# A change to a kernel

A Trainium2 kernel in raw Bass. Each change is traced through the code before it is run; then its result is given, and at the end why.

## The inputs

From the reference program:

~~~python
D_MODEL = 1024
BATCH = 1
SEQ = 256
DEPTH = 2
GRID_W = 64
MEM_LEN = 256
HEAD_DIM = 64
DA_HEADS = 4
DA_VDIM = 2 * HEAD_DIM
DA_QK = DA_HEADS * 2 * HEAD_DIM
DA_V = DA_HEADS * DA_VDIM
Q_BLOCK = 128
NA_HEADS = 8
NA_W = NA_HEADS * HEAD_DIM
NA_WIN_ROWS = 8
NA_WIN_COLS = 16
NA_QCOLS = 16
NA_KCOLS = 32
SC_W = 512
SC_K = 3
N_BRANCH = 3
BRANCH_W = 512
IN_SPLITS = (DA_QK, DA_QK, DA_V, NA_W, NA_W, NA_W, SC_W, SC_W, SC_W, N_BRANCH * D_MODEL)
IN_COLS = 7680
XA_HEADS = 4
XA_DIM = D_MODEL // XA_HEADS
D_FF = 2816
FFN_K = 3
ROPE_THETA = 10000.0
LN_EPS = 1e-5
D_MIX = D_MODEL
GLA_HEADS = 4
GLA_DK = 64
GLA_DV = 128
GLA_QK = GLA_HEADS * GLA_DK
GLA_WIDTH = GLA_HEADS * GLA_DV
GLA_LOWRANK = 16
GLA_TAU = 16.0
GLA_CHUNK = 64
SSD_HEADS = 8
SSD_HEADDIM = 64
SSD_WIDTH = SSD_HEADS * SSD_HEADDIM
SSD_GROUPS = 2
SSD_STATE = 64
SSD_BC = SSD_GROUPS * SSD_STATE
SSD_CONV = 4
SSD_CONV_DIM = SSD_WIDTH + 2 * SSD_BC
SSD_CHUNK = 128
D_FF_2 = 3584
N_EXPERTS = 8
TOP_K = 2
EPS = 1e-6
def setup_inputs(seed=0):
    out = dict(first_inputs(seed))
    for name, value in second_inputs(seed + 1).items():
        if name != "x":
            out[name + "_2"] = value
    return out
def setup_inputs(seed=0):
    import zlib
    import numpy as np
    out = dict(_drawn_inputs(seed))
    spreads = {}
    factors = {'lam_q1': 3.766,
     'lam_q2': 4.191,
     'lam_k2': 5.825,
     'subln_g': 8.0,
     'rpb': 8.0,
     'ffn_conv_b': 7.385,
     'norm1_w_2': 3.745,
     'gla_a_b_2': 5.076,
     'gla_norm_w_2': 8.0,
     'conv_b_2': 6.269,
     'ssd_norm_w_2': 26.762,
     'norm2_w_2': 3.473,
     'final_norm_w_2': 23.072,
     'd_skip_2': 30.057}
    for name, (base, spread) in spreads.items():
        noise = np.random.default_rng([zlib.crc32(name.encode()), seed]).standard_normal(out[name].shape)
        drawn = base * np.exp(spread * noise) if base else spread * noise
        out[name] = __import__('jax').numpy.asarray(drawn.astype(out[name].dtype))
    for name, factor in factors.items():
        out[name] = (out[name] * factor).astype(out[name].dtype)
    return out
~~~

## The kernel

This version passes the check below. Parts that the changes do not touch are left out, as marked.

~~~python
import math
from contextlib import ExitStack, contextmanager
import numpy as np
import concourse.bass as bass
from concourse import mybir
F32 = mybir.dt.float32
F32R = mybir.dt.float32r
ALU = mybir.AluOpType
ACT = mybir.ActivationFunctionType
AX = mybir.AxisListType
P = 128
TOK = 256
D = 1024
KD = D // P
DEPTH = 2
ALPHA = (2.0 * DEPTH) ** 0.25
SLOTS = 9
CH = 2048
# ... lines 19 to 21 left out
EC = 896
ETILES = EC // P
# ... lines 24 to 35 left out
NARROW = 40
POOL_LOW = range(3, 14)
DT_AT = 32
class Follow:
    def __init__(self, eng, own, given=()):
        self.eng, self.own, self.last = eng, own, own
        self.here, self.followed = {s.name: 1 for s in given}, set()
    def now(self, sem):
        return self.here.get(sem.name, 0)
    def bump(self, sem, by=1):
        self.followed.add(sem.name)
        self.here[sem.name] = self.here.get(sem.name, 0) + by
    def next(self, sem, by=1):
        self.bump(sem, by)
        return self.now(sem)
    def count(self, sem):
        self.last = sem if sem is not None else self.own
        self.bump(self.last)
        return self.last
    @contextmanager
    def trip(self, per):
        start = dict(self.here)
        yield
        wrong = {s: self.here.get(s, 0) - start.get(s, 0) for s in set(self.here) | set(per)
                 if s in self.followed and per.get(s, 0) != self.here.get(s, 0) - start.get(s, 0)}
        if wrong:
            BAD.append((per, wrong))
        for s in set(per) - self.followed:
            self.here[s] = start.get(s, 0) + per[s]
C_ID, C_ROT, C_COS, C_SIN, C_TRI, C_BAN, C_DIAG, C_WIN, C_HALF, C_EPS1, C_EPS2, C_ONE, C_IOTA = (
    0, 128, 256, 512, 768, 896, 1024, 1152, 1216, 1218, 1219, 1220, 1221)
C_ALL = C_IOTA + P
A_LNG, A_LNB, A_SUB, A_SCW, A_FF, A_LAM0, A_LAM1, A_LAMV = 0, 24, 48, 49, 61, 149, 150, 151
A_ALL = A_LAMV + 256
B_N1, B_N2, B_ADA, B_AB, B_GN, B_CW, B_CB, B_DTB, B_ALOG, B_DS, B_SN = 0, 8, 16, 64, 66, 67, 91, 97, 105, 113, 117
B_ALL = B_SN + 4
LAYER1 = {
# ... lines 73 to 117 left out
def program(nc, io):
    w_in, w_branch, w_mix, xa_q, xa_kv, xa_o, ffn_in, ffn_out = (
        io[n] for n in ("w_in", "w_branch", "w_mix_out", "xa_q", "xa_kv", "xa_o", "ffn_w_in", "ffn_w_out"))
    with ExitStack() as ctx:
# ... lines 122 to 125 left out
        def sem(name):
            return ctx.enter_context(nc.semaphore(name))
        def tiles(ap, k):
            return ap.rearrange("p (k t) -> p k t", k=k)
# ... lines 130 to 137 left out
        merged = tiles(work[:, CH:2 * CH], KD)
        bias = work[:, 0:3072].rearrange("p (h j c) -> p h j c", h=8, j=6)
        memT = sb("memT", KD, TOK)
        kb = sb("kb", 4, TOK)
# ... lines 142 to 145 left out
        scores = sb("scores", 2, 512)
        probs = sb("probs", 2, 512)
        const = sb("const", C_ALL)
# ... lines 149 to 151 left out
        par2 = [par[:, l * B_ALL:(l + 1) * B_ALL] for l in range(DEPTH)]
# ... lines 153 to 172 left out
        with ExitStack() as loads:
            with ExitStack() as twin:
                xs = [in_scope(twin, n, KD, TOK, dt=F32R) for n in ("xs_hi", "xs_lo")]
# ... lines 176 to 185 left out
            with ExitStack() as mixer:
                qa, ka, qb, gb, gc, hc = (in_scope(mixer, n, 4, TOK) for n in ("qa", "ka", "qb", "gb", "gc", "hc"))
# ... lines 188 to 205 left out
        ident = const[:, C_ID:C_ID + P]
# ... lines 207 to 209 left out
        eps1, eps2, one = (const[:, c:c + 1] for c in (C_EPS1, C_EPS2, C_ONE))
        banks = ctx.enter_context(nc.psum_tensor("bank", [P, 8, 512], F32))
        bank = [banks[:, b, :] for b in range(8)]
        alr = scores[:, 1, 0:TOK]
# ... lines 214 to 216 left out
        ktok = [hc[:, 2 * m:2 * m + 2, :] for m in range(2)]
        att = flat[:, 4096:5120].rearrange("p (a h t) -> p a h t", a=2, h=4)
        spare = [[qhalf[a][m][:, :, :].rearrange("p k t -> p (k t)") for m in range(2)] for a in range(2)]
        states = spare[0][0][:, 0:768].rearrange("p (n j v) -> p n j v", n=3, j=2)
        cmg, btok, state = tiles(spare[0][1][:, 0:512], 2), spare[0][1][:, 512:640], spare[1][0][:, 0:512]
# ... lines 222 to 227 stand in the diff
        logit, best, placef, pair = small[:, 0:16], small[:, 16:32], small[:, 32:48], small[:, 48:56]
        htok = work[:, CH:2 * CH].rearrange("p (t d) -> p t d", t=2)
        ye = memT[:, 4:8, :].rearrange("p k t -> p (k t)")
        select, weigh = (tiles(kb[:, i, :], 2) for i in range(2))
        esilu, eact = flat[:, 0:EC], flat[:, 1024:1024 + EC]
        both = tiles(banks[:, 6:8, :].rearrange("p b c -> p (b c)")[:, 0:EC], ETILES)
        back = kb[:, 2, :]
        slots = const[:, C_IOTA:C_IOTA + P]
        w_loaded = [sem(f"w_loaded{s}") for s in range(6)]
        w_used = [sem(f"w_used{s}") for s in range(6)]
        bank_full = [sem(f"bank_full{b}") for b in range(8)]
        bank_free = [sem(f"bank_free{b}") for b in range(8)]
        tensor_step, vector_step, scalar_step, pool_step = (sem(n + "_step") for n in ("tensor", "vector", "scalar", "pool"))
        inputs_in, mem_in, par_in, bias_in, par2_in = (sem(n) for n in ("inputs_in", "mem_in", "par_in", "bias_in", "par2_in"))
# ... lines 242 to 256 left out
        mod_scaled, folded, mods_full, mods_taken = sem("mod_scaled"), sem("folded"), sem("mods_full"), sem("mods_taken")
# ... lines 258 to 260 left out
        product_ready, act_hi_ready = ([sem(f"{n}{i}") for i in range(2)] for n in ("product_ready", "act_hi_ready"))
        part_hi, part_done, gate_silu, turn_ready, turned, eact_hi_ready, eact_ready = (sem(n) for n in (
# ... lines 263 to 271 stand in the diff
            "conv_in", "conv_silu", "dt_ln", "dta_ready", "seg_ready", "seg_exp", "ssd_in", "state_in"))
        back_full, back_free, result_full, result_free, part_taken = (sem(n) for n in (
# ... lines 274 to 278 left out
        free = w_used + bank_free + [result_free, down_done]
# ... lines 280 to 339 left out
        def _(sp):
# ... lines 341 to 345 left out
            def load(pieces, s, loaded=w_loaded, apart=None):
# ... lines 347 to 352 left out
                dst = tiles(ring(s)[:, 0:k * n], k)
# ... lines 354 to 380 left out
            for l in range(DEPTH):
# ... lines 382 to 392 left out
                else:
                    sp.dma_start(router_w[:, :, :], kpn(io["router_w_2"][0])).then_inc(router_in, 16)
                    def experts():
                        for e in range(EXPERTS):
                            for c, (kind, step, i) in enumerate(PARTS):
                                if kind == "down":
                                    part = kpn(wd[0, e, step * EC:(step + 1) * EC, :])[:, 2 * i:min(2 * i + 2, ETILES), :]
                                else:
                                    part = kpn((wg if kind == "gate" else wu)[0, e])[:, 2 * i:2 * i + 2, step * EC:(step + 1) * EC]
# ... lines 402 to 407 left out
        def _(pool):
# ... lines 409 to 419 left out
            pool.wait_ge(windows_out, 16 * DEPTH)
# ... lines 421 to 426 left out
            for l in range(DEPTH):
                with f.trip(LAYERS[l]):
# ... lines 429 to 431 left out
                    pool.dma_start(par[:, :], io["par1"][l]).then_inc(par_in, 16)
                    for side in range(2):
                        for h in range(8):
# ... lines 435 to 437 left out
                            pool.dma_start(bias[64 * side:64 * side + 64, h], src).then_inc(bias_in, 16)
                    pool.wait_ge(mean_ready, f.now(mean_ready) + 2)
                    f.bump(mean_ready, 3)
# ... lines 441 to 443 left out
            f.bump(x_ready)
# ... lines 445 to 450 stand in the diff
                pool.wait_ge(chunk_hi, count + 1)
                pool.wait_ge(chunk_lo, count)
                pool.tensor_tensor(ring_low[:, at, 0:n], ring(at)[:, 0:n], high[:, 0:n].bitcast(F32), ALU.subtract).then_inc(chunk_lo, 1)
# ... lines 454 to 460 left out
            def experts():
                for e in range(EXPERTS):
                    for c, (kind, step, i) in enumerate(PARTS):
# ... lines 464 to 466 left out
                        if c % 4 == 3:
                            pool.wait_ge(part_hi, f.now(part_hi))
                            pool.tensor_tensor(ew_lo[:, h, 0:n], ring(c % 6)[:, 0:n], ew_hi[:, h, 0:n].bitcast(F32),
                                               ALU.subtract).then_inc(w_used[c % 6], 1)
# ... lines 471 to 474 left out
            for q in range(4):
                pool.wait_ge(answer_ready, q + 1)
                pool.dma_start(kpn(io["out"])[:, 2 * q:2 * q + 2, :], yT[:, 2 * q:2 * q + 2, :]).then_inc(out_done, 16)
            pool.wait_ge(out_done, 64)
        @block.tensor
        def _(pe):
            f = Follow(pe, tensor_step, free)
            spent = []
            def mm(out, lhsT, rhs, start, stop, done=None, **kw):
                ins = nc.tensor.matmul(out, lhsT, rhs, start=start, stop=stop, **kw)
                if done is not None:
                    ins.then_inc(f.count(done), 1)
                elif spent:
                    ins.then_inc(f.count(w_used[spent.pop()]), 1)
            def open_bank(b):
                pe.wait_ge(bank_free[b], f.now(bank_free[b]))
                f.bump(bank_free[b])
# ... lines 492 to 500 left out
            def three(b, i, x, k=KD, turned=False, order=None, before=None, mixer=False):
                count, at, high = mixer_place(l, i)[0:3] if mixer else (CHUNKS * l + i, SLOT_OF[i % 4], highs[i % 3])
                pe.wait_ge(chunk_lo, count + 1)
                open_bank(b)
                wh, wl = tiles(high[:, 0:k * CW], k), tiles(ring_low[:, at, 0:k * CW], k)
                order = order or [(p, t, j) for j in range(2) for t in range(k) for p in range(3)]
                released = max(n for n, (p, t, j) in enumerate(order) if p < 2)
                for n, (p, t, j) in enumerate(order):
                    if before is not None:
                        before(p, t, j)
                    w, y, cols, out = wl if p == 2 else wh, x[p == 1], slice(j * P, (j + 1) * P), bank[b][:, j * TOK:(j + 1) * TOK]
                    lhsT, rhs = (y[:, t, cols], w[:, t, :]) if turned else (w[:, t, cols], y[:, t, :])
                    if n == released:
                        nc.tensor.matmul(out, lhsT, rhs, start=False, stop=False, skip_group_check=True).then_inc(chunk_done, 1)
                    else:
                        end = n == len(order) - 1
                        mm(out, lhsT, rhs, n == 0, end, bank_full[b] if end else None, skip_group_check=True)
                spent.append(at)
# ... lines 519 to 541 left out
            def modulation(at, folds, first, full=False):
                for n in folds:
                    for j in range(2):
                        ins = nc.tensor.matmul(bank[at][:, 2 * (n - first) + j:2 * (n - first) + j + 1], fold(n)[:, j * P:(j + 1) * P], one,
# ... lines 546 to 548 left out
            def taken(b):
                pe.wait_ge(bank_free[b], f.now(bank_free[b]))
# ... lines 551 to 786 left out
            for l in range(DEPTH):
                if l == 0:
                    pe.wait_ge(mods_taken, DEPTH)
                    norm_var((4, 6))
                else:
                    modulation(3, range(29, 33), 24)
                    norm_var((0, 2), (0, 8), lambda: modulation(3, range(33, 36), 24, True))
                    pe.wait_ge(mods_taken, DEPTH + 2)
                three_normed(0, 0, mixer=True)
                for b in (1, 2):
                    three(b, b, xs, mixer=True)
                narrow(3)
                three(0, 4, xs, mixer=True)
                pe.wait_ge(rows_ready, l + 1)
# ... lines 801 to 814 stand in the diff
                    mm(bank[5][:, 8 * c:8 * c + 8], tri, dta[:, c, :], True, True)
                mm(bank[5][:, 16:24], ones[:, :], dta[:, 0, :], True, True, bank_full[5])
                for q in range(4):
                    open_bank(q)
                    for i in range(4):
# ... lines 820 to 825 stand in the diff
                    open_bank(2 + t)
                    for j in range(4):
                        ins = nc.tensor.transpose(bank[2 + t][:, j * P:(j + 1) * P], qb[:, j, t * P:(t + 1) * P], ident)
                    ins.then_inc(f.count(bank_full[2 + t]), 1)
                open_bank(1)
                nc.tensor.transpose(bank[1][:, 0:P], ka[:, 0, 0:P], ident).then_inc(f.count(bank_full[1]), 1)
                pe.wait_ge(gla_in, f.next(gla_in))
                open_bank(0)
                for t in range(2):
                    for j in range(2):
                        ins = nc.tensor.transpose(bank[0][:, (2 * t + j) * P:(2 * t + j + 1) * P], ktail[:, j, t * P:(t + 1) * P], ident)
                ins.then_inc(f.count(bank_full[0]), 1)
# ... lines 838 to 843 left out
                open_bank(1)
                for c in range(2):
                    for g in range(2):
                        mm(bank[1][:, (2 * c + g) * P:(2 * c + g + 1) * P], ka[:, 0, c * P:(c + 1) * P], cmg[:, g, c * P:(c + 1) * P],
                           True, True, bank_full[1] if (c, g) == (1, 1) else None)
# ... lines 849 to 856 stand in the diff
                        for m in range(2):
                            h = 2 * j + m
# ... lines 859 to 861 left out
                open_bank(2)
                mm(bank[2][:, :], btok, xw, True, True, bank_full[2])
                three(7, 9, xs, mixer=True)
                taken(5)
# ... lines 866 to 878 left out
                for j in range(2):
                    open_bank(2 + j)
                    for i in range(2):
                        for m in range(2):
                            h = 4 * j + 2 * i + m
                            for c in range(2):
                                out = bank[2 + j][64 * m:64 * m + 64, i * TOK + c * P:i * TOK + (c + 1) * P]
                                mm(out, vb[:, c, h * 64:h * 64 + 64], seg[:, c, h, :], True, c == 0, skip_group_check=True)
# ... lines 887 to 893 stand in the diff
                           normed_sum if (h, t) == (3, 1) else None)
                pe.wait_ge(normed_sq, f.next(normed_sq))
                taken(2)
                for t in range(2):
                    for j in range(4):
                        mm(bank[2][:, t:t + 1], hc[:, j, t * P:(t + 1) * P], ones[:, 0:1], j == 0, j == 3,
# ... lines 900 to 946 left out
                else:
# ... lines 948 to 956 left out
                    for q in range(4):
                        open_bank(4 + q)
                        for i in range(4):
                            ins = nc.tensor.transpose(bank[4 + q][:, i * P:(i + 1) * P],
# ... lines 961 to 977 left out
                    def part(c, k, n):
# ... lines 979 to 990 left out
                    def turn():
                        pe.wait_ge(turn_ready, f.next(turn_ready))
                        for j in range(ETILES):
                            ins = nc.tensor.transpose(both[:, j, :], eact[:, j * P:(j + 1) * P], ident)
# ... lines 995 to 1060 left out
        def _(dve):
# ... lines 1062 to 1064 left out
            def pairs(b):
                return tiles(bank[b][:, :], 2)
            def take(b, dst, src=None):
                dve.wait_ge(bank_full[b], f.next(bank_full[b]))
                v.tensor_copy(dst, pairs(b) if src is None else src).then_inc(f.count(bank_free[b]), 1)
# ... lines 1070 to 1158 left out
            for l in range(DEPTH):
                with f.trip(LAYERS[l]):
# ... lines 1161 to 1308 left out
                    for h in range(4):
                        b, part = 2 + h % 2, slice(2 * h, 2 * h + 2)
# ... lines 1311 to 1326 left out
                    def form(p, i):
# ... lines 1328 to 1339 left out
                        for j in range(2):
                            v.scalar_tensor_tensor(conva[:, p, j, 0:TOK - 1], g[:, j, 1:TOK], ffp[:, 4 * j + 2:4 * j + 3],
                                                   conva[:, p, j, 0:TOK - 1], ALU.mult, ALU.add).then_inc(f.count(conv_ready[p] if j else vector_step), 1)
# ... lines 1343 to 1359 left out
                    if l + 1 < DEPTH:
                        normed(yT, par[:, A_LNG + 16:A_LNG + 24], par[:, A_LNB + 16:A_LNB + 24], xs, behind_inverse)
                    else:
                        normed(yT, par[:, A_LNG + 16:A_LNG + 24], covered=behind_inverse)
            def rms_gain(l, which, done=None):
                v.scalar_tensor_tensor(gain[:, :], mods[:, l, 24 * which + 8:24 * which + 16], 1.0,
                                       par2[l][:, 8 * which:8 * which + 8], ALU.add, ALU.mult).then_inc(f.count(done), 1)
            def add_gated(l, which, n, b, done):
                for i in range(2):
# ... lines 1369 to 1375 stand in the diff
            with_bias(0, 2, 0, 48)
            for l in range(DEPTH):
                p2 = par2[l]
# ... lines 1379 to 1384 left out
                    rms_gain(1, 0)
                    dve.wait_ge(f.last, f.now(f.last))
# ... lines 1387 to 1450 stand in the diff
                    else:
                        cum = cumr[:, q * 512:(q + 1) * 512]
                        take(q, cum, bank[q][:, :])
                        dve.wait_ge(f.last, f.now(f.last))
                    for i in range(4):
                        c, h = q // 2, 4 * (q % 2) + i
                        v.scalar_tensor_tensor(seg[:, c, h, :], cum[:, i * P:(i + 1) * P], cumt[:, 8 * c + h:8 * c + h + 1],
                                               const[:, C_BAN:C_BAN + P], ALU.subtract, ALU.add).then_inc(
                                                   f.count(seg_ready if (q, i) == (3, 3) else bank_free[q] if q < 2 and i == 3 else vector_step), 1)
                dve.wait_ge(cum_exp, f.next(cum_exp))
                grow2, shrink, tail = tiles(probs[:, 1, :], 2), tiles(scores[:, 0, :], 2), tiles(scores[:, 1, :], 2)
                qs = tiles(probs[:, 0, :], 2)
                v.scalar_tensor_tensor(qs, qa[:, 0:2, :], 0.125, grow2, ALU.mult, ALU.mult).then_inc(f.count(vector_step), 1)
                v.tensor_tensor(ke, qa[:, 2:4, :], shrink, ALU.mult).then_inc(f.count(vector_step), 1)
# ... lines 1465 to 1467 left out
                v.tensor_tensor(ktail, qa[:, 2:4, :], tail, ALU.mult).then_inc(f.count(gla_in), 1)
                for t in range(2):
                    dve.wait_ge(bank_full[2 + t], f.next(bank_full[2 + t]))
                    v.tensor_tensor(tiles(vb[:, t, :], 8), tiles(bank[2 + t][:, :], 8),
                                    dt[:, 8 * t:8 * t + 8].rearrange("p (h o) -> p h o", o=1).broadcast_to([P, 8, 64]), ALU.mult).then_inc(f.count(bank_free[2 + t]), 1)
                take(1, btok, bank[1][:, 0:P])
                dve.wait_ge(bank_full[0], f.next(bank_full[0]))
                for m in range(2):
                    v.tensor_scalar(ktok[m], pairs(0), half[m], None, ALU.mult).then_inc(f.count(bank_free[0] if m else vector_step), 1)
                allow = const[:, C_DIAG:C_DIAG + P].bitcast(mybir.dt.uint32)
                for a in range(2):
                    dve.wait_ge(bank_full[2 + a], f.next(bank_full[2 + a]))
                    v.copy_predicated(att[:, a, :, :], spread(allow, 4), tiles(bank[2 + a][:, :], 4)).then_inc(f.count(bank_free[2 + a]), 1)
# ... lines 1481 to 1484 left out
                for c in range(2):
                    for g in range(2):
                        s = seg[:, c, 4 * g:4 * g + 4, :]
                        v.tensor_tensor(s, s, spread(bank[1][:, (2 * c + g) * P:(2 * c + g + 1) * P], 4), ALU.mult).then_inc(f.count(bank_free[1] if (c, g) == (1, 1) else vector_step), 1)
# ... lines 1489 to 1492 left out
                for j in range(2):
                    dve.wait_ge(bank_full[4 + j], f.next(bank_full[4 + j]))
                    for n in range(3):
                        new = bank[4 + j][:, n * P:(n + 1) * P]
                        if n == 0:
                            ins = v.tensor_copy(states[:, 0, j, :], new)
                        else:
                            at = j * TOK + n * 64 + 63
                            ins = v.scalar_tensor_tensor(states[:, n, j, :], states[:, n - 1, j, :], probs[:, 1, at:at + 1], new, ALU.mult, ALU.add)
                        ins.then_inc(f.count(bank_free[4 + j] if n == 2 else vector_step), 1)
                        dve.wait_ge(f.last, f.now(f.last))
                take(2, state, bank[2][:, :])
# ... lines 1505 to 1512 stand in the diff
                        t = 2 * j + i
                        v.scalar_tensor_tensor(merged[:, 4 + t, :], qb[:, t, :], p2[:, B_DS + t:B_DS + t + 1], pairs(2 + j)[:, i, :],
                                               ALU.mult, ALU.add).then_inc(f.count(bank_free[2 + j] if i else vector_step), 1)
                dve.wait_ge(f.last, f.now(f.last))
                dve.wait_ge(gates_in, f.next(gates_in))
                v.tensor_tensor(merged[:, 4:8, :], merged[:, 4:8, :], gc[:, :, :], ALU.mult).then_inc(f.count(vector_step), 1)
                dve.wait_ge(f.last, f.now(f.last))
                v.tensor_tensor(hc[:, :, :], merged[:, 4:8, :], merged[:, 4:8, :], ALU.mult).then_inc(f.count(normed_sq), 1)
# ... lines 1521 to 1523 left out
                for j in range(2):
                    dve.wait_ge(bank_full[4 + j], f.next(bank_full[4 + j]))
                    v.scalar_tensor_tensor(merged[:, 2 * j:2 * j + 2, :], merged[:, 2 * j:2 * j + 2, :], p2[:, B_GN:B_GN + 1], pairs(4 + j),
                                           ALU.mult, ALU.mult).then_inc(f.count(bank_free[4 + j]), 1)
                dve.wait_ge(bank_full[3], f.next(bank_full[3]))
                for j in range(4):
                    ins = v.scalar_tensor_tensor(merged[:, 4 + j, :], merged[:, 4 + j, :], p2[:, B_SN + j:B_SN + j + 1], bank[3][:, 0:TOK],
                                                 ALU.mult, ALU.mult)
                ins.then_inc(f.count(merged_ready), 1)
                dve.wait_ge(f.last, f.now(f.last))
                def out_low(t):
                    dve.wait_ge(src_hi, 12 * DEPTH + 2 * l + (1 if t else 2))
                    hi, lo = (out_hi, out_lo) if t else (xs[0][:, 0:4, :], xs[1][:, 0:4, :])
                    v.tensor_tensor(lo[:, :, :], merged[:, t:t + 4, :], hi[:, :, :].bitcast(F32), ALU.subtract).then_inc(src_lo, 1)
# ... lines 1538 to 1674 left out
        def _(eng):
            f = Follow(eng, scalar_step, free)
            a = nc.scalar
            def take(b, dst, src=None):
                eng.wait_ge(bank_full[b], f.next(bank_full[b]))
                a.copy(dst, tiles(bank[b][:, :], 2) if src is None else src).then_inc(f.count(bank_free[b]), 1)
# ... lines 1681 to 1693 left out
            def mixer_high(l, i):
                count, at, high, n = mixer_place(l, i)
                loads[at] += 32 if i == 3 else 16
                eng.wait_ge(w_loaded[at], loads[at])
                if i >= 3:
                    eng.wait_ge(chunk_done, count - 2)
                elif l:
                    eng.wait_ge(*((folded, 48), (down_done, 33), (ffn_summed, 9))[i])
                else:
                    eng.wait_ge(*((folded, 24), (down_done, 20), (ffn_summed, 5))[i])
                a.copy(high[:, 0:n], ring(at)[:, 0:n]).then_inc(chunk_hi, 1)
# ... lines 1705 to 1780 left out
            for l in range(DEPTH):
                with f.trip(LAYERS[l]):
# ... lines 1783 to 1790 left out
                    for u in range(18):
                        if u < 16:
                            exps(u)
                        for k in fills(u):
                            b, i, c = 6 + k % 2, k % 2, 6 + k
                            if k < 2:
                                eng.wait_ge(bank_full[b], f.next(bank_full[b]))
                                for m in range(2):
                                    a.activation(qhalf[1][m][:, 2 * i:2 * i + 2, :], tiles(bank[b][:, :], 2), ACT.Copy,
                                                 scale=half[m]).then_inc(f.count(bank_free[b] if m else scalar_step), 1)
# ... lines 1801 to 1829 left out
                    def mix_high(n):
                        part = slice(2 * n, 2 * n + 2)
# ... lines 1832 to 1900 left out
            f.bump(x_ready, -1)
            for l in range(DEPTH):
                if l == 0:
                    norm(eps2, xT, x_ready, False, same=True)
# ... lines 1905 to 1920 stand in the diff
                a.activation(scores[:, 0, :], scores[:, 0, :], ACT.Exp, scale=-1.0).then_inc(f.count(scalar_step), 1)
                eng.wait_ge(f.last, f.now(f.last))
                a.activation(dtabs, dtabs, ACT.Ln, bias=one).then_inc(f.count(dt_ln), 1)
                a.activation(scores[:, 0, :], scores[:, 0, :], ACT.Ln, bias=one).then_inc(f.count(decay_ln), 1)
                a.preload_act_table(ACT.Exp)
# ... lines 1926 to 1943 stand in the diff
                a.preload_act_table(ACT.Silu)
                a.activation(gc[:, :, :], gc[:, :, :], ACT.Silu).then_inc(f.count(gates_in), 1)
                take(6, gb[:, 0:2, :])
                eng.wait_ge(f.last, f.now(f.last))
                a.activation(gb[:, 0:2, :], gb[:, 0:2, :], ACT.Silu).then_inc(f.count(gates_in), 1)
                mixer_high(l, 13)
                a.preload_act_table(ACT.Sqrt)
                eng.wait_ge(normed_sum, f.next(normed_sum))
                a.activation(std[:, 4:12], bank[4][:, 0:8], ACT.Sqrt, bias=eps2, scale=1.0 * D // P).then_inc(f.count(normed_std), 1)
                eng.wait_ge(normed_sum, f.next(normed_sum))
                a.activation(std[:, 12:14], bank[2][:, 0:2], ACT.Sqrt, bias=eps2, scale=2.0).then_inc(f.count(normed_std), 1)
                a.preload_act_table(ACT.Silu)
                eng.wait_ge(merged_ready, 2 * l + 1)
                a.copy(out_hi[:, :, :], merged[:, 4:8, :]).then_inc(src_hi, 1)
# ... lines 1958 to 1962 left out
                a.copy(xs[0][:, 0:4, :], merged[:, 0:4, :]).then_inc(src_hi, 1)
# ... lines 1964 to 2025 left out
def constants():
# ... lines 2027 to 2037 left out
    j, i = np.arange(P)[:, None], np.arange(P)[None, :]
    c[:, C_TRI:C_TRI + P] = j <= i
    c[:, C_BAN:C_BAN + P] = np.where(j <= i, 0.0, NEG)
    c[:, C_DIAG:C_DIAG + P] = (j <= i) & (j // 64 == i // 64)
    q, k = np.arange(64)[:, None], np.arange(64)[None, :]
    start = np.clip(q - 8, 0, 48)
    c[:, C_WIN:C_WIN + 64] = np.tile(np.where((k >= start) & (k < start + 16), 0.0, NEG), (2, 1))
    for m in range(2):
        c[64 * m:64 * m + 64, C_HALF + m] = 1.0
    c[:, C_EPS1], c[:, C_EPS2], c[:, C_ONE] = 1e-5, 1e-6, 1.0
    c[:, C_IOTA:C_IOTA + P] = np.arange(1, P + 1)
    return c
def columns(vector):
    v = np.asarray(vector)
    return np.moveaxis(v.reshape(-1, P), 0, 1)
def rows(vector):
    return np.broadcast_to(np.asarray(vector).reshape(1, -1), (P, np.asarray(vector).size))
BIG = ["w_in", "w_branch", "w_mix_out", "xa_q", "xa_kv", "xa_o", "ffn_w_in", "ffn_w_out", "ada_w_2", "w_in_2", "gla_a_w_2",
       "w_out_2", "ffn_w_gate_2", "ffn_w_up_2", "ffn_w_down_2", "router_w_2", "moe_w_gate_2", "moe_w_up_2", "moe_w_down_2"]
def layout(i):
# ... lines 2058 to 2063 stand in the diff
    par1 = np.zeros((DEPTH, P, A_ALL), np.float32)
    par2 = np.zeros((DEPTH, P, B_ALL), np.float32)
    for l in range(DEPTH):
        init = 0.8 - 0.6 * math.exp(-0.3 * l)
        taps = np.concatenate([np.asarray(i["ffn_conv_w"])[l], np.asarray(i["ffn_conv_b"])[l][None]], axis=0)
        par1[l, :, A_LNG:A_LNG + 24] = columns(np.asarray(i["ln_g"])[l])
        par1[l, :, A_LNB:A_LNB + 24] = columns(np.asarray(i["ln_b"])[l])
        par1[l, :, A_SUB:A_SUB + 1] = columns(np.asarray(i["subln_g"])[l])
        par1[l, :, A_SCW:A_SCW + 12] = columns(np.asarray(i["sc_conv_w"])[l])
# ... lines 2073 to 2077 left out
        for at, value in ((B_N1, columns(np.asarray(i["norm1_w_2"])[l])), (B_N2, columns(np.asarray(i["norm2_w_2"])[l])),
                          (B_ADA, columns(np.asarray(i["ada_b_2"])[l])), (B_AB, columns(np.asarray(i["gla_a_b_2"])[l])),
                          (B_GN, columns(np.asarray(i["gla_norm_w_2"])[l])), (B_CW, columns(np.asarray(i["conv_w_2"])[l])),
                          (B_CB, columns(np.asarray(i["conv_b_2"])[l])), (B_DTB, rows(np.asarray(i["dt_bias_2"])[l])),
                          (B_ALOG, rows(np.asarray(i["a_log_2"])[l])),
                          (B_DS, columns(np.repeat(np.asarray(i["d_skip_2"])[l], 64))),
# ... lines 2084 to 2090 left out
def kernel(**inputs):
# ... lines 2092 to 2094 left out
    arrays = layout(inputs)
    io = {n: nc.dram_tensor(f"in_{n}", a.shape, F32, kind="ExternalInput").ap() for n, a in arrays.items()}
    io["out"] = nc.dram_tensor("outT", (D, TOK), F32, kind="ExternalOutput").ap()
    io["windows"] = nc.dram_tensor("windows", (DEPTH, 64, 8, 7, 127), F32, kind="Internal").ap()
# ... lines 2099 to 2101 left out
~~~

## The check

Each version is built for the chip and then run in the instruction-level simulator with its race detector on. The run must end, and the outputs must be finite and agree with the reference within bounds. A version can fail by a data race, a semaphore race, a deadlock, NaN or inf, wrong values, a read of memory that it has not written, or a refusal by the build. The simulator fills memory that was never written with NaN and refuses most reads of bytes that still belong to an earlier tile.

## Change 1, to the kernel above

~~~diff
--- before.py
+++ after.py
@@ -222,6 +222,7 @@
         osq = memT[:, 4:8, :]
         cme = memT[:, 0:4, :].rearrange("p k t -> p (k t)").rearrange("p (h t) -> p h t", h=8)
         cumr, ecum = flat[:, 0:CH], flat[:, 5120:6144]
+        zt = ka[:, 2:4, :]
         seg = flat[:, CH:2 * CH].rearrange("p (c h t) -> p c h t", c=2, h=8)
         xw = kb[:, 0:2, :].rearrange("p k t -> p (k t)")
         dtraw, dtabs, dt, aexp, wtail = (small[:, c:c + n] for c, n in ((0, 16), (16, 16), (32, 16), (48, 8), (56, 8)))
@@ -263,9 +264,9 @@
             "part_hi", "part_done", "gate_silu", "turn_ready", "turned", "eact_hi_ready", "eact_ready"))
         gather_full, gather_hi, gather_free = sem("gather_full"), sem("gather_hi"), sem("gather_free")
         ffn_summed, out_done = sem("ffn_summed"), sem("out_done")
-        rows_ready, router_in = sem("rows_ready"), sem("router_in")
-        alr_ready, decay_in, decay_ln, cum_ready, cum_exp, gla_in = (sem(n) for n in (
-            "alr_ready", "decay_in", "decay_ln", "cum_ready", "cum_exp", "gla_in"))
+        rows_ready, router_in, osq_ready = sem("rows_ready"), sem("router_in"), sem("osq_ready")
+        conv_raw, decay_in, decay_ln, decay_out, cum_ready, cum_exp, gla_in = (sem(n) for n in (
+            "conv_raw", "decay_in", "decay_ln", "decay_out", "cum_ready", "cum_exp", "gla_in"))
         normed_sq, normed_sum, normed_std, normed_inv, dt_in, gates_in = (sem(n) for n in (
             "normed_sq", "normed_sum", "normed_std", "normed_inv", "dt_in", "gates_in"))
         conv_in, conv_silu, dt_ln, dta_ready, seg_ready, seg_exp, ssd_in, state_in = (sem(n) for n in (
@@ -445,6 +446,7 @@
             for l in range(DEPTH):
                 pool.dma_start(par2[l], io["par2"][l]).then_inc(par2_in, 16)
                 pool.dma_start(kb[0:16, 2 + l, :], io["gla_a_w_2"][l]).then_inc(par2_in, 16)
+                pool.dma_start(kb[32:33, 2 + l, :], io["gla_a_b_2"][l]).then_inc(par2_in, 16)
             pool.dma_start(eln[:, 0:8], io["fin"]).then_inc(par2_in, 16)
             def mixer_low(l, i):
                 count, at, high, n = mixer_place(l, i)
@@ -801,14 +803,14 @@
                 for j in range(2):
                     mm(bank[3][:, TOK + 8 * j:TOK + 8 * j + 8], alr[DT_AT:NARROW, j * P:(j + 1) * P], ident[DT_AT:NARROW, DT_AT:NARROW],
                        True, True, bank_full[3] if j else None)
-                three(1, 5, xs, mixer=True)
                 open_bank(2)
-                for j in range(2):
-                    mm(bank[2][:, j * TOK:(j + 1) * TOK], kb[0:16, 2 + l, j * P:(j + 1) * P], alr[0:16, :], True, True,
-                       bank_full[2] if j else None)
-                three(6, 6, xs, turned=True, mixer=True)
+                for t in range(2):
+                    part = bank[2][:, t * TOK:(t + 1) * TOK]
+                    mm(part, alr[0:16, t * P:(t + 1) * P], kb[0:16, 2 + l, :], True, False)
+                    mm(part, one[32:33, :].to_broadcast([1, P]), kb[32:33, 2 + l, :], False, True, bank_full[2] if t else None)
                 if l:
                     modulation(4, range(36, 48), 24, True)
+                three(1, 5, xs, mixer=True)
                 pe.wait_ge(dta_ready, f.next(dta_ready))
                 open_bank(5)
                 for c in range(2):
@@ -820,6 +822,15 @@
                         c, h = q // 2, 4 * (q % 2) + i
                         mm(bank[q][:, i * P:(i + 1) * P], dta[:, c, h:h + 1].to_broadcast([P, P]), tri, True, True,
                            bank_full[q] if i == 3 else None)
+                pe.wait_ge(decay_out, f.next(decay_out))
+                open_bank(4)
+                if l:
+                    pe.wait_ge(mods_taken, 5)
+                for j in range(2):
+                    for t in range(2):
+                        mm(bank[4][:, j * TOK + t * P:j * TOK + (t + 1) * P], zt[:, t, j * P:(j + 1) * P], const[:, C_DIAG:C_DIAG + P],
+                           True, True, bank_full[4] if j and t else None)
+                three(6, 6, xs, turned=True, mixer=True)
                 three(7, 7, xs, turned=True, mixer=True)
                 pe.wait_ge(conv_silu, f.next(conv_silu))
                 for t in range(2):
@@ -849,8 +860,6 @@
                 three(6, 8, xs, mixer=True)
                 taken(0)
                 taken(7)
-                if l:
-                    pe.wait_ge(mods_taken, 5)
                 for j in range(2):
                     open_bank(4 + j)
                     for n in range(3):
@@ -887,7 +896,7 @@
                             mm(out, state[:, h * 64:h * 64 + 64], cme[:, h, :], False, True,
                                bank_full[2 + j] if (i, m) == (1, 1) else None, skip_group_check=True)
                 three(6, 10, xs, mixer=True)
-                pe.wait_ge(normed_sq, f.next(normed_sq))
+                pe.wait_ge(osq_ready, f.next(osq_ready, 2))
                 for h in range(4):
                     for t in range(2):
                         mm(bank[4][:, 2 * h + t:2 * h + t + 1], osq[:, h, t * P:(t + 1) * P], ones[:, 0:1], True, True,
@@ -1369,7 +1378,7 @@
                     k = 2 * n + i
                     v.scalar_tensor_tensor(xT[:, k, :], pairs(b)[:, i, :], mods[:, l, 24 * which + 16 + k:24 * which + 17 + k],
                                            xT[:, k, :], ALU.mult, ALU.add).then_inc(f.count(done if i else vector_step), 1)
-            dve.wait_ge(par2_in, f.next(par2_in, 80))
+            dve.wait_ge(par2_in, f.next(par2_in, 112))
             def with_bias(l, n, at, end):
                 dve.wait_ge(mods_taken, n)
                 v.tensor_tensor(mods[:, l, at:end], mods[:, l, at:end], par2[l][:, B_ADA + at:B_ADA + end], ALU.add).then_inc(f.count(vector_step), 1)
@@ -1387,64 +1396,57 @@
                 if l == 0:
                     rms_gain(0, 0)
                 normed(xT, gain, mods[:, l, 0:8], xs, late_gain if l else None)
-                for c, dst in enumerate([hc[:, 0:2, :], hc[:, 2:4, :], kb[:, 0:2, :]]):
-                    take(c, dst)
-                dve.wait_ge(f.last, f.now(f.last))
+                v.memset(att, 0.0).then_inc(f.count(vector_step), 1)
                 raw = [hc[:, j, :] for j in range(4)] + [kb[:, j, :] for j in range(2)]
                 dst = [qb[:, j, :] for j in range(4)] + [ka[:, j, :] for j in range(2)]
-                for tap in (3, 2, 1, 0):
-                    s = 3 - tap
-                    for j in range(6):
-                        w = p2[:, B_CW + 6 * tap + j:B_CW + 6 * tap + j + 1]
-                        if s == 0:
-                            ins = v.tensor_scalar(dst[j], raw[j], w, p2[:, B_CB + j:B_CB + j + 1], ALU.mult, ALU.add)
-                        else:
-                            ins = v.scalar_tensor_tensor(dst[j][:, s:TOK], raw[j][:, 0:TOK - s], w, dst[j][:, s:TOK], ALU.mult, ALU.add)
-                    ins.then_inc(f.count(conv_in if tap == 0 else vector_step), 1)
-                    if tap == 3:
-                        dve.wait_ge(bank_full[3], f.next(bank_full[3]))
-                        v.tensor_copy(alr[0:NARROW, :], bank[3][0:NARROW, 0:TOK]).then_inc(rows_ready, 1)
-                    dve.wait_ge(f.last, f.now(f.last))
+                for c in range(3):
+                    f.bump(bank_full[c])
+                    f.bump(bank_free[c])
+                    dve.wait_ge(conv_raw, f.next(conv_raw))
+                    for tap in (2, 1, 0):
+                        back_by = 3 - tap
+                        for j in (2 * c, 2 * c + 1):
+                            w = p2[:, B_CW + 6 * tap + j:B_CW + 6 * tap + j + 1]
+                            ins = v.scalar_tensor_tensor(dst[j][:, back_by:TOK], raw[j][:, 0:TOK - back_by], w, dst[j][:, back_by:TOK],
+                                                         ALU.mult, ALU.add)
+                        ins.then_inc(f.count(conv_in if (c, tap) == (2, 0) else vector_step), 1)
+                        if tap:
+                            dve.wait_ge(f.last, f.now(f.last))
+                dve.wait_ge(bank_full[3], f.next(bank_full[3]))
+                v.tensor_copy(alr[0:NARROW, :], bank[3][0:NARROW, 0:TOK]).then_inc(rows_ready, 1)
                 dve.wait_ge(bank_full[3], f.next(bank_full[3]))
                 v.tensor_tensor(tiles(dtraw, 2), tiles(bank[3][:, TOK:TOK + 16], 2), spread(p2[:, B_DTB:B_DTB + 8], 2), ALU.add).then_inc(f.count(bank_free[3]), 1)
                 dve.wait_ge(f.last, f.now(f.last))
                 v.scalar_tensor_tensor(dtabs, dtraw, -1.0, dtraw, ALU.mult, ALU.max).then_inc(f.count(dt_in), 1)
-                for c in range(2):
-                    take(c, qa[:, 2 * c:2 * c + 2, :])
-                dve.wait_ge(bank_full[2], f.next(bank_full[2]))
-                z = ka[:, 2:4, :]
+                take(2, zt)
+                dve.wait_ge(f.last, f.now(f.last))
+                v.scalar_tensor_tensor(tiles(scores[:, 0, :], 2), zt, -1.0, zt, ALU.mult, ALU.max).then_inc(f.count(decay_in), 1)
+                take(0, qa[:, 0:2, :])
                 if l:
                     mods_take(4, 1, 24, 24, 4)
                     with_bias(1, 5, 24, 48)
-                for j in range(2):
-                    v.tensor_scalar(z[:, j, :], pairs(2)[:, j, :], p2[:, B_AB + j:B_AB + j + 1], None, ALU.add).then_inc(f.count(bank_free[2] if j else vector_step), 1)
-                dve.wait_ge(f.last, f.now(f.last))
-                v.scalar_tensor_tensor(tiles(scores[:, 0, :], 2), z, -1.0, z, ALU.mult, ALU.max).then_inc(f.count(decay_in), 1)
                 dve.wait_ge(dt_ln, f.next(dt_ln))
                 v.scalar_tensor_tensor(dt, dtraw, 0.0, dtabs, ALU.max, ALU.add).then_inc(f.count(vector_step), 1)
                 dve.wait_ge(f.last, f.now(f.last))
                 v.scalar_tensor_tensor(dta[:, :, :], tiles(dt, 2), -1.0, spread(aexp, 2), ALU.mult, ALU.mult).then_inc(f.count(dta_ready), 1)
                 dve.wait_ge(decay_ln, f.next(decay_ln))
-                v.scalar_tensor_tensor(z, z, 0.0, tiles(scores[:, 0, :], 2), ALU.min, ALU.subtract).then_inc(f.count(vector_step), 1)
-                dve.wait_ge(f.last, f.now(f.last))
-                v.tensor_scalar(z, z, 1.0 / 16, None, ALU.mult).then_inc(f.count(vector_step), 1)
-                dve.wait_ge(f.last, f.now(f.last))
-                run = probs[:, 0, :].rearrange("p (n c) -> p n c", c=64)
-                zc = z.rearrange("p j (n c) -> p (j n) c", c=64)
-                for n in range(8):
-                    ins = v.tensor_tensor_scan(run[:, n, :], one.to_broadcast([P, 64]), zc[:, n, :], 0.0, ALU.mult, ALU.add)
-                ins.then_inc(f.count(vector_step), 1)
-                dve.wait_ge(f.last, f.now(f.last))
-                v.tensor_tensor(scores[:, 1, :].rearrange("p (n c) -> p n c", c=64), run[:, :, 63:64].broadcast_to([P, 8, 64]), run,
-                                ALU.subtract).then_inc(f.count(cum_ready), 1)
+                v.scalar_tensor_tensor(zt, zt, 0.0, tiles(scores[:, 0, :], 2), ALU.min, ALU.subtract).then_inc(f.count(decay_out), 1)
+                take(1, qa[:, 2:4, :])
                 dve.wait_ge(conv_silu, f.next(conv_silu))
                 for g in range(2):
                     v.tensor_scalar(cmg[:, g, :], ka[:, 1, :], half[g], None, ALU.mult).then_inc(f.count(ssd_in if g else vector_step), 1)
-                v.memset(att, 0.0).then_inc(f.count(vector_step), 1)
                 take(5, cumt[:, :], bank[5][:, 0:24])
                 dve.wait_ge(f.last, f.now(f.last))
                 v.scalar_tensor_tensor(wtail, cumt[:, 16:24], float(D), cumt[:, 0:8], ALU.mult, ALU.subtract).then_inc(f.count(vector_step), 1)
                 for q in range(4):
+                    if q == 2:
+                        run = probs[:, 0, :].rearrange("p (n c) -> p n c", c=64)
+                        dve.wait_ge(bank_full[4], f.next(bank_full[4]))
+                        f.bump(bank_free[4])
+                        v.tensor_copy(probs[:, 0, :], bank[4]).then_inc(f.count(vector_step), 1)
+                        dve.wait_ge(f.last, f.now(f.last))
+                        v.tensor_tensor(scores[:, 1, :].rearrange("p (n c) -> p n c", c=64), run[:, :, 63:64].broadcast_to([P, 8, 64]), run,
+                                        ALU.subtract).then_inc(f.count(cum_ready), 1)
                     if q < 2:
                         dve.wait_ge(bank_full[q], f.next(bank_full[q]))
                         cum = bank[q]
@@ -1505,8 +1507,6 @@
                 grown(1, pair_ready)
                 for j in range(2):
                     take(j, merged[:, 2 * j:2 * j + 2, :])
-                dve.wait_ge(f.last, f.now(f.last))
-                v.tensor_tensor(osq, merged[:, 0:4, :], merged[:, 0:4, :], ALU.mult).then_inc(f.count(normed_sq), 1)
                 for j in range(2):
                     dve.wait_ge(bank_full[2 + j], f.next(bank_full[2 + j]))
                     for i in range(2):
@@ -1905,16 +1905,29 @@
                 else:
                     norm(eps2, xT, added, True, (0, 2))
                 biased(xs[0], mods[:, l, 0:8], x_hi_ready, x_hi_ready)
-                for i in range(3, 7):
-                    mixer_high(l, i)
+                def conv_first(c):
+                    dst, raw = ((qb, hc), (qb, hc), (ka, kb))[c]
+                    at = 2 * (c % 2)
+                    eng.wait_ge(bank_full[c], f.next(bank_full[c]))
+                    a.copy(raw[:, at:at + 2, :], tiles(bank[c][:, :], 2))
+                    for i in range(2):
+                        w = B_CW + 18 + 2 * c + i
+                        ins = a.activation(dst[:, at + i, :], bank[c][:, i * TOK:(i + 1) * TOK], ACT.Identity,
+                                           bias=par2[l][:, B_CB + 2 * c + i:B_CB + 2 * c + i + 1], scale=par2[l][:, w:w + 1])
+                        ins.then_inc(conv_raw if i else bank_free[c], 1)
+                for c in range(3):
+                    if c < 2:
+                        mixer_high(l, 3 + c)
+                    conv_first(c)
+                mixer_high(l, 5)
+                mixer_high(l, 6)
+                for b, n in ((0, 3), (1, 4), (2, 7)):
+                    f.bump(bank_full[b], n)
                 eng.wait_ge(conv_in, f.next(conv_in))
                 a.activation(qb[:, :, :], qb[:, :, :], ACT.Silu).then_inc(f.count(scalar_step), 1)
                 a.activation(ka[:, 0:2, :], ka[:, 0:2, :], ACT.Silu).then_inc(f.count(conv_silu), 1)
                 a.activation(aexp, par2[l][:, B_ALOG:B_ALOG + 8], ACT.Exp).then_inc(f.count(scalar_step), 1)
                 mixer_high(l, 7)
-                for b, n in ((4, 2), (5, 3)):
-                    f.bump(bank_full[b], n)
-                    f.bump(bank_free[b], n)
                 eng.wait_ge(dt_in, f.next(dt_in))
                 a.activation(dtabs, dtabs, ACT.Exp, scale=-1.0).then_inc(f.count(scalar_step), 1)
                 eng.wait_ge(decay_in, f.next(decay_in))
@@ -1926,18 +1939,26 @@
                 mixer_high(l, 8)
                 take(6, va[:, :, 0:CW])
                 mixer_high(l, 9)
+                eng.wait_ge(bank_full[4], f.next(bank_full[4]))
+                a.activation(probs[:, 1, :], bank[4], ACT.Exp, scale=1.0 / 16).then_inc(f.count(scalar_step), 1)
+                a.activation(scores[:, 0, :], bank[4], ACT.Exp, scale=-1.0 / 16).then_inc(f.count(bank_free[4]), 1)
+                for b, n in ((4, 2), (5, 3)):
+                    f.bump(bank_full[b], n)
+                    f.bump(bank_free[b], n)
                 eng.wait_ge(cum_ready, f.next(cum_ready))
-                a.activation(probs[:, 1, :], probs[:, 0, :], ACT.Exp).then_inc(f.count(scalar_step), 1)
-                a.activation(scores[:, 0, :], probs[:, 0, :], ACT.Exp, scale=-1.0).then_inc(f.count(scalar_step), 1)
-                a.activation(scores[:, 1, :], scores[:, 1, :], ACT.Exp).then_inc(f.count(cum_exp), 1)
+                a.activation(scores[:, 1, :], scores[:, 1, :], ACT.Exp, scale=1.0 / 16).then_inc(f.count(cum_exp), 1)
                 eng.wait_ge(seg_ready, f.next(seg_ready))
                 a.activation(flat[:, CH:2 * CH], flat[:, CH:2 * CH], ACT.Exp).then_inc(f.count(scalar_step), 1)
                 a.activation(ecum, cumr[:, 1024:2048], ACT.Exp).then_inc(f.count(scalar_step), 1)
                 a.activation(wtail, wtail, ACT.Exp).then_inc(f.count(seg_exp), 1)
                 take(7, va[:, :, CW:2 * CW])
                 mixer_high(l, 10)
+                mixer_high(l, 11)
+                for j in range(2):
+                    eng.wait_ge(bank_full[j], f.next(bank_full[j]))
+                    a.activation(osq[:, 2 * j:2 * j + 2, :], tiles(bank[j][:, :], 2), ACT.Square).then_inc(osq_ready, 1)
+                    f.bump(bank_full[j])
                 take(6, gc[:, 0:2, :])
-                mixer_high(l, 11)
                 take(7, gc[:, 2:4, :])
                 mixer_high(l, 12)
                 eng.wait_ge(f.last, f.now(f.last))
@@ -2058,6 +2079,7 @@
     arrays = {n: np.ascontiguousarray(i[n]) for n in BIG}
     arrays["xT"] = np.ascontiguousarray(np.asarray(i["x"])[0].T)
     arrays["memT"] = np.ascontiguousarray(np.asarray(i["mem"])[0].T)
+    arrays["gla_a_b_2"] = np.asarray(i["gla_a_b_2"]).reshape(DEPTH, 1, -1)
     arrays["const"] = constants()
     arrays["eln"] = np.concatenate([columns(i["emb_ln_g"]), columns(i["emb_ln_b"]), columns(i["c_2"])], axis=1)
     arrays["fin"] = np.ascontiguousarray(columns(i["final_norm_w_2"]))
~~~

### Trace

1. Hunks in order.
 - `zt = ka[:, 2:4, :]` names the decay buffer.
 - Semaphores: `osq_ready`, `conv_raw` and `decay_out` come in; `alr_ready` goes.
 - Pool: one more DMA per layer, into `kb[32:33, 2 + l, :]`.
 - PE: the decay product is turned to token-major in bank 2 with a bias matmul. `three(1, 5)` moves behind it. A new product of `zt` with `C_DIAG` goes into bank 4, and `three(6, 6)` follows it. The `mods_taken` wait moves up and an `osq_ready` wait replaces a `normed_sq` wait.
 - DVE: the `par2_in` wait becomes 112, the att memset moves early, conv runs taps 2..0 only, the scan is removed, bank 4 is copied at `q == 2`, and the osq multiply is removed.
 - ScalarE: `conv_first`, exps of bank 4 with scale 1/16, squares into `osq`, ledger bumps.
 - Host: array `gla_a_b_2` reshaped to (2, 1, 256).

2. Parameter loads. Before: 2 layers x 2 DMAs + `fin` = 5 x 16 = 80. Now 2 x 3 + 1 = 7 x 16 = 112, the new constant. The DMA source `[1, 256]` matches `kb[32:33, 2 + l, :]`. PE reads that row after `rows_ready`, which DVE issues after its 112 wait. ScalarE now reads `par2[l]` in `conv_first`. It first waits `bank_full[c]`, filled from `xs`, which DVE normalises after the same wait. Closed.

3. Does `conv_first` free a bank too soon? `ins.then_inc(conv_raw if i else bank_free[c], 1)` frees at i = 0, while i = 1 still reads columns 256..511.
 - Bank 0: its next writer is `three(0, 4)`, behind `pe.wait_ge(chunk_lo, count + 1)`. That low part needs `chunk_hi` of `mixer_high(l, 4)`, queued on ScalarE after all of `conv_first(0)`. The Trainium skill's PSUM page calls the ScalarE queue strict FIFO, and engine-attached updates fire on completion.
 - Banks 1 and 2: their next writers come after `pe.wait_ge(rows_ready, l + 1)`. DVE raises that only after three `conv_raw` waits, each given by an i = 1 instruction.
 Early release, but each later writer is held by something else.

4. Conv values. For c = 0, 1, 2 the destinations are qb 0:2, qb 2:4, ka 0:2, and raw is hc 0:2, hc 2:4, kb 0:2. The weight `B_CW + 18 + 2c + i` is tap 3, since 6 x 3 = 18. DVE adds taps 2, 1, 0 with shifts 1, 2, 3 and waits `f.last` after taps 2 and 1. The raw copy precedes the `conv_raw` increment on the same queue. `conv_in` sits on (2, 0), the last one. The ka 2:4 half is apart from conv. Closed.

5. Decay product. lhsT `alr[0:16, 128 tokens]`, rhs `kb[0:16, 2+l, :]`, output [128 tokens, 256 channels]. The bias adds ones [1,128] times the bias row; both operands start at partition 32. Start True then False/stop True; the t = 1 start clears bits of the closed t = 0 group but not its data. A remaining question is hardware: the K=16 matmul and the K=1 matmul sit in different row tiles and write one bank, and the skill's PSUM page says such writes at once can collide. PE issues them in order, and no printed line separates them by a wait. This stays a possible conflict, dependent on whether the simulator models row-tile overlap.

6. Log-sigmoid and running sum. `zt` becomes min(z,0) - ln(1+exp(-|z|)), then `decay_out`. The matmul `zt[:, t, j*P:(j+1)*P]` with `C_DIAG` ((j <= i) within one 64 block) gives the channel-major inclusive sum at column j*256 + t*128, the layout of the old scan. The removed 1/16 returns as `scale=1.0 / 16`, `-1.0 / 16` and again on the tail. Values agree.

7. Waits for ever? PE before `three(6, 6)`:
 - `dta_ready` needs `dt_ln`; ScalarE reaches it after `decay_in`, which needs bank 2 only.
 - Bank 0 is freed by `take(0, qa...)`, bank 1 by `take(1, qa...)` after `decay_ln`, bank 2 by `take(2, zt)`.
 - `mixer_high(8)` needs chunks 0..5 done; `three(1, 5)` comes before any of those PE waits.
 - `take(6, va)` and `mixer_high(9)` need `three(6, 6)`, after `decay_out`, which needs only the earlier Ln.
 - DVE at q = 2 needs `bank_full[4]`, filled before `three(6, 6)`; ScalarE's `cum_ready` wait follows.
 - ScalarE's squares wait for the linear attention outputs in banks 0 and 1. These precede `three(6, 10)`, which needs `take(6, gc...)` behind the squares.
 No cycle in the printed lines.

8. Ledgers. ScalarE, bank 4: one wait, then bump 2 (states, broadcast) = 3 fills; bank 5 keeps 3. Bank 0: raw 1, bump 3 (chunk 4, q0, ktail), next is 5; DVE's own `take(0, merged...)` is also its fifth. Bank 1: 1 + 4, next is 6, after chunk 5, q1, btok and the (c, g) products. Bank 2: seven printed fills in the mixer against 1 + 7 = 8. The extra one, like the later `f.bump(bank_full[j])` on 0 and 1, has to match one further fill of each bank, in lines that are left out. All three show the same surplus of one, so the pattern is uniform.

9. Bank 4 reuse. Layer 1's modulation results are in bank 4; `pe.wait_ge(mods_taken, 5)` now precedes the new matmuls. ScalarE frees bank 4 after its second exp, while DVE's copy into `probs[:, 0, :]` has no free of its own. The next writer, the states, follows `pe.wait_ge(gla_in, ...)`, and `gla_in` is raised on DVE after that copy. `scores[:, 0, :]` is overwritten after `bank_full[4]`, hence after DVE read it for `decay_out`. `scores[:, 1, :]` overwrites `alr` after PE has used it. Closed for data order.

10. Two readers of one bank. ScalarE's exps and DVE's copy of bank 4 both wait only for `bank_full[4]`; squares and `take(j, merged...)` share banks 0 and 1 likewise. The PSUM page says reads against reads raise a collision on the chip. No data changes between them. A bank-timing check would object. Open risk.

11. `osq`. Two increments per layer meet `f.next(osq_ready, 2)`: 2, then 4. `normed_sq` has one increment left (hc) and one PE wait left. PE does not rewrite banks 0 or 1 before the `osq_ready` wait. Closed.

12. The early `v.memset(att, 0.0)` writes flat 4096:5120 right after `normed`. For layer 1, folds 36..47 are still unread by PE. Where `fold(n)` lives is left out, so overlap cannot be decided. Printed writers after this point (cumr, seg, ecum) touch flat only later. Residual risk.

13. Weighing. No certain fault appears. The riskiest new accesses are the two-engine bank reads and the mixed row tiles, both in class B; next come the unseen layer-1 ledgers. The early bank 0 release is closed by `pe.wait_ge(chunk_lo, count + 1)`, and the bank 4 reuse by the `gla_in` wait. The forecast is a pass with moderate doubt.

Verdict before the run: it passes the check (chance of passing: 66 in 100).

### Result

The version failed with a data race.

~~~text
PsumBankConflict: PSUM bank conflict (core 0): PE WRITE(bank) and the earlier PE WRITE(bank) both use PSUM bank 2, partitions 0-31, and nothing orders them: the earlier instruction is PE instruction #9411 and engine PE is only synchronized with PE instructions through #9360. PSUM collision: two Tensor Engine matmuls from different row tiles (stationary operands at SBUF partitions 0 and 32, tiling mode 32x128) write the same PSUM bank quadrant (partitions 0-127 and 0-127) without ordering. The PE array runs different row tiles of one tiling mode concurrently; on trn2 this is NRT error 1004 (PSUM_COLLISION) at 4 or more fp32 columns per matmul and silently wrong sums at 1-2 columns.
Prior Instruction I-12899 :  PE Matmult wait:S[bank_free2]>=32 out=[dt.float32@bank_set+1024:[[4096, 128], [1, 256]]] in=[dt.float32@kb_set+512:[[1024, 16], [1, 256]], dt.float32@scores_set+512:[[1024, 16], [1, 128]]] start_tensor_calc=True stop_tensor_calc=False tile_size=(32, 128) tile_position=(0, 0) 
Current Instruction I-12900 :  PE Matmult out=[dt.float32@bank_set+1024:[[4096, 128], [1, 256]]] in=[dt.float32@kb_set+33280:[[1024, 1], [1, 256]], dt.float32@const_set+44388:[[1349, 1], [0, 128]]] start_tensor_calc=False stop_tensor_calc=True tile_size=(32, 128) tile_position=(32, 0) 
~~~

## Trying a fix

Step 5 names it: I-12899 (tile 0) and I-12900, the bias at partition 32, write bank 2 unordered. The bias must enter row tile 0: row 16, picked by an `ident` column over 17 rows. Step 10's shared reads of banks 4, 0 and 1 also need ordering.

~~~diff
--- before.py
+++ after.py
@@ -447,5 +447,5 @@
                 pool.dma_start(par2[l], io["par2"][l]).then_inc(par2_in, 16)
                 pool.dma_start(kb[0:16, 2 + l, :], io["gla_a_w_2"][l]).then_inc(par2_in, 16)
-                pool.dma_start(kb[32:33, 2 + l, :], io["gla_a_b_2"][l]).then_inc(par2_in, 16)
+                pool.dma_start(kb[16:17, 2 + l, :], io["gla_a_b_2"][l]).then_inc(par2_in, 16)
             pool.dma_start(eln[:, 0:8], io["fin"]).then_inc(par2_in, 16)
             def mixer_low(l, i):
@@ -808,5 +808,5 @@
                     part = bank[2][:, t * TOK:(t + 1) * TOK]
                     mm(part, alr[0:16, t * P:(t + 1) * P], kb[0:16, 2 + l, :], True, False)
-                    mm(part, one[32:33, :].to_broadcast([1, P]), kb[32:33, 2 + l, :], False, True, bank_full[2] if t else None)
+                    mm(part, ident[0:17, 16:17].to_broadcast([17, P]), kb[0:17, 2 + l, :], False, True, bank_full[2] if t else None)
                 if l:
                     modulation(4, range(36, 48), 24, True)
@@ -1507,4 +1507,5 @@
                 grown(1, pair_ready)
                 for j in range(2):
+                    dve.wait_ge(osq_ready, f.next(osq_ready))
                     take(j, merged[:, 2 * j:2 * j + 2, :])
                 for j in range(2):
@@ -1941,4 +1942,5 @@
                 mixer_high(l, 9)
                 eng.wait_ge(bank_full[4], f.next(bank_full[4]))
+                eng.wait_ge(cum_ready, f.next(cum_ready))
                 a.activation(probs[:, 1, :], bank[4], ACT.Exp, scale=1.0 / 16).then_inc(f.count(scalar_step), 1)
                 a.activation(scores[:, 0, :], bank[4], ACT.Exp, scale=-1.0 / 16).then_inc(f.count(bank_free[4]), 1)
@@ -1946,5 +1948,4 @@
                     f.bump(bank_full[b], n)
                     f.bump(bank_free[b], n)
-                eng.wait_ge(cum_ready, f.next(cum_ready))
                 a.activation(scores[:, 1, :], scores[:, 1, :], ACT.Exp, scale=1.0 / 16).then_inc(f.count(cum_exp), 1)
                 eng.wait_ge(seg_ready, f.next(seg_ready))
~~~

Both matmuls now start at partition 0. The `ident` column is zero over the sixteen weight rows and one at the bias row, so the sum is unchanged. ScalarE reads bank 4 after DVE's copy, and DVE takes banks 0 and 1 after the squares; the printed lines show no cycle. The chief risks are the early `att` memset, the left-out ledgers and any unseen user of `kb` row 16. A pass is more likely than not. Chance of passing: 66 in 100.

The patched version passed the check.

The pass confirms that one row tile for both matmuls ends the reported conflict; the patched version was not run on a chip. The patch cures the fault. "The bias must enter row tile 0" is too strong: a wait on the first matmul's completion would also order the pair. The ordering of banks 4, 0 and 1 was not tested alone. It gives up overlapping reads, and waiting for `cum_ready` also covers a subtraction after DVE's copy.

## Why change 1 failed

Two TensorE matmuls from different row tiles of one tiling mode can run concurrently, so queue order does not keep their writes to one bank and quadrant apart; the message and the Trainium skill's PSUM page both give this rule. Before the change each half of bank 2 came from a single matmul with `alr[0:16, :]` as its operand, so no second row tile wrote there. A chip would be harmed: at 256 columns both sources give error 1004.

The trace in hindsight. Step 5 reached the exact pair and found that "no printed line separates them by a wait". It then left the matter to "whether the simulator models row-tile overlap", and step 13 forecast a pass. The start partitions, the shared bank and the adjacent issue, set against the PSUM page's measured rule, already made the missing order certain.

Step 10 says of two engines reading one bank that "No data changes between them". That holds for the bank's contents, but it does not make the reads safe: the PSUM page says that colliding readers mostly get wrong data. In the failing version ScalarE's exps and DVE's `v.tensor_copy(probs[:, 0, :], bank[4])` waited only for `bank_full[4]`, and the squares and `take(j, merged...)` only for `bank_full[j]`. No run shows whether the checker flags these.

The patched version orders both pairs: the exps follow `cum_ready`, which DVE raises after its copy, and each `take(j, merged...)` follows its square through `osq_ready`.

To carry over. When a matmul is to write a PSUM bank that another matmul also writes, in one accumulation group or not, compare the row tiles of the two, which the operands' start partitions give: different row tiles of one tiling mode that write the same bank and quadrant with nothing but queue order between them can collide, although both are on TensorE.
